# A change to a kernel

A Trainium2 kernel in raw Bass. Each change is traced through the code before it is run; then its result is given, and at the end why.

## The inputs

From the reference program:

~~~python
D_MODEL = 1024
BATCH = 1
SEQ = 256
DEPTH = 2
N_A_LAYERS = DEPTH // 2
N_B_LAYERS = DEPTH - N_A_LAYERS
N_HEADS = 8
HEAD_DIM = D_MODEL // N_HEADS
N_KV_HEADS = 2
HEAD_GROUP = N_HEADS // N_KV_HEADS
KV_DIM = N_KV_HEADS * HEAD_DIM
IDX_HEADS = 4
IDX_DIM = 64
IDX_TOPK_MAX = 256
DSA_Q_BLOCK = 128
MOBA_BLOCK = 256
MOBA_TOPK = 3
MOBA_Q_CHUNK = 16
N_GROUPS = 4
EXPERTS_PER_GROUP = 8
N_EXPERTS = N_GROUPS * EXPERTS_PER_GROUP
TOP_EXPERTS = 2
D_EXPERT = 512
MOE_ROW_BLOCK = 128
PLE_DIM = 256
ALPHA = (2.0 * DEPTH) ** 0.25
BETA = (8.0 * DEPTH) ** -0.25
LN_EPS = 1e-5
A_SPLITS = (D_MODEL, D_MODEL + KV_DIM, D_MODEL + 2 * KV_DIM,
            D_MODEL + 2 * KV_DIM + IDX_HEADS * IDX_DIM,
            D_MODEL + 2 * KV_DIM + IDX_HEADS * IDX_DIM + IDX_DIM)
A_COLS = A_SPLITS[-1] + IDX_HEADS
kernel_name = 'yoco_dsa_moba_hmoe_trunk'
_drawn_inputs = setup_inputs
def setup_inputs(seed: int = 0) -> dict:
    key = jax.random.key(seed)
    ks = jax.random.split(key, 18)
    f32 = jnp.float32
    def nrm(k, shape, scale):
        return jax.random.normal(k, shape, f32) * scale
    a_col_scale = jnp.concatenate([
        jnp.ones((D_MODEL + KV_DIM,), f32),
        jnp.full((KV_DIM,), BETA, f32),
        jnp.ones((A_COLS - D_MODEL - 2 * KV_DIM,), f32)])
    kv_col_scale = jnp.concatenate([jnp.ones((KV_DIM,), f32), jnp.full((KV_DIM,), BETA, f32)])
    return {
        'x': nrm(ks[0], (BATCH, SEQ, D_MODEL), 1.0),
        'p': nrm(ks[1], (DEPTH, BATCH, SEQ, PLE_DIM), 1.0),
        'w_in_a': nrm(ks[2], (N_A_LAYERS, D_MODEL, A_COLS), D_MODEL ** -0.5) * a_col_scale,
        'w_o_a': nrm(ks[3], (N_A_LAYERS, D_MODEL, D_MODEL), BETA * D_MODEL ** -0.5),
        'w_kv_shared': nrm(ks[4], (D_MODEL, 2 * KV_DIM), D_MODEL ** -0.5) * kv_col_scale,
        'w_q_b': nrm(ks[5], (N_B_LAYERS, D_MODEL, D_MODEL), D_MODEL ** -0.5),
        'w_o_b': nrm(ks[6], (N_B_LAYERS, D_MODEL, D_MODEL), BETA * D_MODEL ** -0.5),
        'w_router_group': nrm(ks[7], (DEPTH, D_MODEL, N_GROUPS), D_MODEL ** -0.5),
        'b_router_group': nrm(ks[8], (DEPTH, N_GROUPS), 0.01),
        'w_router_expert': nrm(ks[9], (DEPTH, D_MODEL, N_EXPERTS), D_MODEL ** -0.5),
        'b_router_expert': nrm(ks[10], (DEPTH, N_EXPERTS), 0.01),
        'w_gate': nrm(ks[11], (DEPTH, N_EXPERTS, D_MODEL, D_EXPERT), D_MODEL ** -0.5),
        'w_up': nrm(ks[12], (DEPTH, N_EXPERTS, D_MODEL, D_EXPERT), D_MODEL ** -0.5),
        'w_down': nrm(ks[13], (DEPTH, N_EXPERTS, D_EXPERT, D_MODEL), BETA * D_EXPERT ** -0.5),
        'w_ple': nrm(ks[14], (DEPTH, PLE_DIM, D_MODEL), BETA * PLE_DIM ** -0.5),
        'w_ple_gate': nrm(ks[15], (DEPTH, D_MODEL, D_MODEL), D_MODEL ** -0.5),
        'ln_g': 1.0 + nrm(ks[16], (DEPTH, 3, D_MODEL), 0.02),
        'ln_b': nrm(ks[17], (DEPTH, 3, D_MODEL), 0.02),
    }
def setup_inputs(seed=0):
    import zlib
    import numpy as np
    out = dict(_drawn_inputs(seed))
    spreads = {}
    factors = {'b_router_group': 7.02, 'b_router_expert': 6.751}
    for name, (base, spread) in spreads.items():
        noise = np.random.default_rng([zlib.crc32(name.encode()), seed]).standard_normal(out[name].shape)
        drawn = base * np.exp(spread * noise) if base else spread * noise
        out[name] = jnp.asarray(drawn.astype(out[name].dtype))
    for name, factor in factors.items():
        out[name] = (out[name] * factor).astype(out[name].dtype)
    return out
~~~

## The kernel

This version passes the check below. Parts that the changes do not touch are left out, as marked.

~~~python
from contextlib import ExitStack
import concourse.bass as bass
from concourse import mybir
ALU = mybir.AluOpType
ACT = mybir.ActivationFunctionType
F32 = mybir.dt.float32
I32 = mybir.dt.int32
AX_X = mybir.AxisListType.X
P = 128
T = 256
TB = T // P
D = 1024
KC = D // P
DEPTH = 2
HEADS, KV_HEADS, HD = 8, 2, 128
GROUP = HEADS // KV_HEADS
KV = KV_HEADS * HD
IDX_HEADS, IDX_DIM = 4, 64
TOPK = min(256, T // 4)
NG, EPG = 4, 8
NE = NG * EPG
F = 512
PLE = 256
PC = PLE // P
ALPHA = (2.0 * DEPTH) ** 0.25
EPS = 1e-5
SCALE = HD ** -0.5
NEG = -1e30
TAKEN = -3e38
AW = P + T
BLK = (slice(0, P), slice(P, AW))
# ... lines 32 to 44 left out
IQ0 = D + 2 * KV
IK0 = IQ0 + IDX_HEADS * IDX_DIM
# ... lines 47 to 53 stand in the diff
            return ctx.enter_context(nc.sbuf_tensor(name, shape, dt))
        def sem(name):
            return ctx.enter_context(nc.semaphore(name))
        bank = [ctx.enter_context(nc.psum_tensor(f"bank{i}", [P, 512], F32)) for i in range(8)]
        ring = sb("ring", [P, SLOTS, SLOT])
        h = sb("h", [P, TB, D])
        acc = sb("acc", [P, TB, D])
        hT = sb("hT", [P, KC, T])
        lnp = sb("lnp", [P, 2, D])
        lnrow = sb("lnrow", [1, D])
        scratch = sb("scratch", [P, SCRATCH])
# ... lines 65 to 71 stand in the diff
        dist = sb("dist", [P, AW])
        causal = sb("causal", [P, AW])
        iota = sb("iota", [P, CAP])
# ... lines 75 to 81 stand in the diff
        em = sb("em", [P, TB, NE])
        etmp = sb("etmp", [P, TB, NE])
# ... lines 84 to 89 left out
        at = [0]
        def view(n):
            at[0] += n
            assert at[0] <= SCRATCH
            return scratch[:, at[0] - n:at[0]]
        qT = view(HEADS * T).rearrange("p (h t) -> p h t", h=HEADS)
        kT = view(KV_HEADS * T).rearrange("p (h t) -> p h t", h=KV_HEADS)
        v = view(TB * KV).rearrange("p (b c) -> p b c", b=TB)
        iqT = view(2 * T).rearrange("p (h t) -> p h t", h=2)
        ikT = view(T)
        iw = view(TB * IDX_HEADS).rearrange("p (b h) -> p b h", b=TB)
# ... lines 101 to 110 stand in the diff
        pick = view(TB * P).rearrange("p (b e s) -> p b e s", b=TB, e=LANES)
        wpick = view(TB * P).rearrange("p (b e s) -> p b e s", b=TB, e=LANES)
# ... lines 113 to 118 left out
        at[0] = 0
        gate = view(4 * 512).rearrange("p (n c) -> p n c", n=4)
        gated = view(4 * 512).rearrange("p (n c) -> p n c", n=4)
        at[0] = 0
        psb = view(DEPTH * TB * PLE).rearrange("p (l b c) -> p l b c", l=DEPTH, b=TB)
        x_in, small_in, p_in = sem("x_in"), sem("small_in"), sem("p_in")
# ... lines 125 to 137 stand in the diff
        ple_dot, gate_dot, gate_sig = sem("ple_dot"), sem("gate_dot"), sem("gate_sig")
        mix_dot, out_sent = sem("mix_dot"), sem("out_sent")
        class Attention:
# ... lines 141 to 146 stand in the diff
                self.relued = sem(f"relued_{layer}")
                self.qk = sem(f"qk_{layer}")
                self.logits = sem(f"logits_{layer}")
                self.peak = sem(f"peak_{layer}")
                self.exps = sem(f"exps_{layer}")
                self.normed = sem(f"normed_{layer}")
                self.p_turn = sem(f"p_turn_{layer}")
                self.probT_ready = sem(f"probT_ready_{layer}")
                self.pv = sem(f"pv_{layer}")
                self.o_copied = sem(f"o_copied_{layer}")
# ... lines 157 to 173 left out
        attn = [Attention(layer) for layer in range(DEPTH)]
# ... lines 175 to 186 left out
        A_IDX = 0
        W_KV, W_Q, W_O, W_PLE = (1, 9), (2, 10), (4, 12), (6, 14)
        BEFORE = (6, 14, len(dense))
        TURN = BEFORE[0] % SLOTS
        assert all(n % SLOTS == TURN for n in BEFORE[:DEPTH]) and len(dense) - BEFORE[1] <= SLOTS
        def dense_slot(j):
            return ring[:, j % SLOTS, 0:dense[j][1] * dense[j][2]].rearrange("p (k n) -> p k n", n=dense[j][2])
        def dense_here(eng, j):
            eng.wait_ge(dense_landed[j % SLOTS], 16 * (j // SLOTS + 1))
# ... lines 196 to 208 left out
        def passes(eng, layer, group, new_round=None):
# ... lines 210 to 227 left out
        def _(sp):
            def load_dense(j):
                sp.dma_start(dense_slot(j), dense[j][0]).then_inc(dense_landed[j % SLOTS], 16)
            def load_expert(S, layer, first_group, c):
# ... lines 232 to 237 left out
                else:
                    r0 = (j - 2 * GATE_CHUNKS) * P
# ... lines 240 to 246 stand in the diff
                for c in range(SLOTS):
                    j = BEFORE[layer] + c - SLOTS
                    if j >= 0:
                        sp.wait_ge(dense_used, j + 1)
                    load_expert(S, layer, 0, c)
                with sp.Fori(0, NGRP // 2 - 1) as i:
                    for c in range(SLOTS, SLOTS + PAIR):
                        sp.wait_ge(S.used, i * PAIR + (c - SLOTS + 1))
# ... lines 255 to 260 left out
                with sp.If(top > CAP):
                    sp.wait_ge(S.used, NGRP * GCH)
                    sp.sem_inc(M.used, SLOTS)
                    with sp.Fori(0, ROUNDS - 1) as r:
                        with sp.Fori(0, NGRP // 2) as i:
                            for c in range(PAIR):
                                sp.wait_ge(M.used, r * (NGRP * GCH) + i * PAIR + (c + 1))
                                load_expert(M, layer, i * 2, c)
                    sp.wait_ge(M.used, SLOTS + (ROUNDS - 1) * NGRP * GCH)
# ... lines 270 to 276 stand in the diff
                           allow_small_or_imprecise_dtypes=True).then_inc(consts_ready, 1)
            nc.gpsimd.iota(dist[:, BLK[1]], [[1, T]], base=-P, channel_multiplier=-1,
# ... lines 279 to 283 left out
            nc.gpsimd.memset(ones[:, :], 1.0).then_inc(consts_ready, 1)
            for n in range(3 * DEPTH):
                for k, par in enumerate((ln_g, ln_b)):
                    rows = 2 * n + k
                    if rows:
                        pool.wait_ge(lnp_ready, rows)
# ... lines 290 to 312 stand in the diff
                    nc.scalar.copy(iqT, bank[4][:, :].rearrange("p (h t) -> p h t", h=2)).then_inc(A.idx_copied, 1)
                    nc.scalar.copy(ikT, bank[5][:, 0:T]).then_inc(A.idx_copied, 1)
# ... lines 315 to 358 stand in the diff
                act.wait_ge(r_exp_in, 2 * layer + 2)
                nc.scalar.activation(small[:, 40:42], small[:, 40:42], ACT.Exp).then_inc(r_exp, 1)
            def expert_group(S, n, g, turn, q, round_=None):
# ... lines 362 to 366 left out
                nc.scalar.activation(sig, bank[2][:, :], ACT.Sigmoid).then_inc(S.sigmoid, 1)
                act.wait_ge(S.mturn, n + 1)
                nc.scalar.copy(midT, bank[6][:, :].rearrange("p (c s) -> p c s", c=DOWN_CHUNKS)).then_inc(S.midT, 1)
# ... lines 370 to 401 stand in the diff
            V = nc.vector
            def link(ins):
# ... lines 404 to 433 stand in the diff
                    for n in range(IDX_HEADS):
                        if b == 0:
                            dve.wait_ge(A.relued, n + 1)
# ... lines 437 to 444 left out
                link(V.tensor_tensor(pen, pen, causal[:, :], ALU.add))
            def attention(layer, A):
# ... lines 447 to 493 stand in the diff
                    each = [P, TB, width]
                    link(V.tensor_tensor(tmp, values, wide(peak.unsqueeze(2), each), ALU.is_equal))
# ... lines 496 to 499 left out
                V.tensor_tensor(gtmp[:, :, :], g, wide(small[:, 34:36].unsqueeze(2), [P, TB, NG]),
                                ALU.subtract).then_inc(r_exp_in, 1)
# ... lines 502 to 530 left out
            def expert_group(S, n, g, turn, q, round_=None):
# ... lines 532 to 547 left out
                for k in range(4):
                    dve.wait_ge(S.comb, n * 4 + (k + 1))
                    a = acc[:, k // 2, (k % 2) * 512:(k % 2 + 1) * 512]
                    V.tensor_tensor(a, a, bank[k][:, :], ALU.add).then_inc(S.added, 1)
            def next_round(done):
                V.tensor_scalar(rank[:, :, :], rank[:, :, :], -float(CAP), None, ALU.add).then_inc(done, 1)
            dve.wait_ge(consts_ready, 5)
            link(V.tensor_scalar(ident[:, :], dist[:, BLK[0]], 0.0, None, ALU.is_equal))
# ... lines 556 to 610 stand in the diff
                    ins = mm(o, hT[:, k, b * P:(b + 1) * P], w[:, k, c0:c0 + n], start=(k == 0), stop=(k == KC - 1))
                return ins
            def index_scores(A):
                dense_here(pe, A_IDX)
# ... lines 615 to 695 stand in the diff
                mm(bank[5][:, NE:2 * NE], ones[:, :], assign[:, 0, :], start=True, stop=False)
                mm(bank[5][:, NE:2 * NE], tri[:, :], assign[:, 1, :], start=False, stop=True)
                for b in range(TB):
                    ins = mm(bank[5][:, 2 * NE:3 * NE], ones[:, :], assign[:, b, :], start=(b == 0), stop=(b == 1))
                ins.then_inc(ranked, 1)
            def expert_group(S, n, g, turn, q, round_=None):
# ... lines 702 to 745 left out
                for k in range(4):
                    b, half_ = k // 2, k % 2
# ... lines 748 to 795 stand in the diff
        arrays[f"in_{name}"] = a
        args.append(nc.dram_tensor(f"in_{name}", a.shape, mybir.dt.from_np(a.dtype), kind="ExternalInput").ap())
# ... lines 798 to 801 left out
~~~

## The check

Each version is built for the chip and then run in the instruction-level simulator with its race detector on. The run must end, and the outputs must be finite and agree with the reference within bounds. A version can fail by a data race, a semaphore race, a deadlock, NaN or inf, wrong values, a read of memory that it has not written, or a refusal by the build. The simulator fills memory that was never written with NaN and refuses most reads of bytes that still belong to an earlier tile.

## Change 1, to the kernel above

~~~diff
--- before.py
+++ after.py
@@ -47,7 +47,7 @@
 IW0 = IK0 + IDX_DIM
 A_COLS = IW0 + IDX_HEADS
 IDXW = A_COLS - IQ0
-def trunk(nc, x, p, w_in_a, w_o_a, w_kv, w_q_b, w_o_b, w_rg, b_rg, w_re, b_re,
+def trunk(nc, x, p, w_in_a, w_o_a, w_kv, w_q_b, w_o_b, w_router, b_router,
           w_gate, w_up, w_down, w_ple, w_pg, ln_g, ln_b, out):
     with ExitStack() as ctx:
         def sb(name, shape, dt=F32):
@@ -65,7 +65,6 @@
         pT = sb("pT", [P, DEPTH, PC, T])
         wr = sb("wr", [P, DEPTH, KC, NG + NE])
         brow = sb("brow", [1, DEPTH, NG + NE])
-        br = sb("br", [P, DEPTH, NG + NE])
         ident = sb("ident", [P, P])
         tri = sb("tri", [P, P])
         ones = sb("ones", [P, P])
@@ -75,7 +74,7 @@
         rev = sb("rev", [P, NE])
         small = sb("small", [P, 64])
         stats = sb("stats", [P, TB, 2, 6])
-        mv = sb("mv", [P, TB, 5])
+        mv = sb("mv", [P, TB, 4])
         lg = sb("lg", [P, TB, NG + NE])
         gsel = sb("gsel", [P, TB, NG])
         gtmp = sb("gtmp", [P, TB, NG])
@@ -101,10 +100,10 @@
         score = view(AW)
         pen = view(AW)
         bias = view(2 * AW).rearrange("p (n c) -> p n c", n=2)
-        prob = view(3 * AW).rearrange("p (n c) -> p n c", n=3)
-        probT = view(2 * AW).rearrange("p (n c) -> p n c", n=2)
+        prob = view(2 * AW).rearrange("p (n c) -> p n c", n=2)
+        probT = view(AW)
         top8 = view(8)
-        at[0] -= 7 * AW + 8
+        at[0] -= 5 * AW + 8
         relu = view(4 * AW).rearrange("p (n c) -> p n c", n=4)
         at[0] = 0
         xgT = view(KC * P).rearrange("p (k s) -> p k s", k=KC)
@@ -125,13 +124,11 @@
         row_in, lnp_ready = sem("row_in"), sem("lnp_ready")
         vs = sem("vector_step")
         consts_ready = sem("consts_ready")
-        bias_dot = sem("bias_dot")
         dense_landed = [sem(f"dense_landed{i}") for i in range(SLOTS)]
         dense_used = sem("dense_used")
         h_ready, turned = sem("h_ready"), sem("turned")
-        hT_a, hT_v = sem("hT_by_scalar"), sem("hT_by_vector")
+        hT_ready = sem("hT_ready")
         p_turned, pT_ready = sem("p_turned"), sem("pT_ready")
-        ln_stats, ln_scaled = sem("ln_stats"), sem("ln_scaled")
         routed, router_dot, ranked = sem("routed"), sem("router_dot"), sem("ranked")
         r_exp_in, r_exp = sem("router_exp_in"), sem("router_exp")
         max_ready = sem("max_ready")
@@ -141,6 +138,7 @@
             def __init__(self, layer):
                 self.idx_copied = sem(f"idx_copied_{layer}")
                 self.k_dot = sem(f"k_dot_{layer}")
+                self.q_dot = sem(f"q_dot_{layer}")
                 self.kv_copied = sem(f"kv_copied_{layer}")
                 self.q_copied = sem(f"q_copied_{layer}")
                 self.rel_dot = sem(f"rel_dot_{layer}")
@@ -240,7 +238,15 @@
                     src = w_down[layer, bass.ds(e0, LANES), r0:r0 + P, :].rearrange("e p n -> p e n")
                 dst = ring[:, (TURN + c) % SLOTS, :].rearrange("p (e n) -> p e n", e=LANES)
                 sp.dma_start(dst, src).then_inc(S.landed[(TURN + c) % SLOTS], 16)
-            for j in range(BEFORE[0]):
+            for b in range(TB):
+                sp.dma_start(h[:, b, :], x[0, b * P:(b + 1) * P, :]).then_inc(x_in, 16)
+            load_dense(A_IDX)
+            load_dense(W_KV[0])
+            sp.dma_start(wr[:, :, :, :], w_router).then_inc(small_in, 16)
+            sp.dma_start(brow[0:1, :, :], b_router).then_inc(small_in, 16)
+            for layer in range(DEPTH):
+                sp.dma_start(psb[:, layer, :, :], p[layer, 0, :, :].rearrange("(b p) c -> p b c", p=P)).then_inc(p_in, 16)
+            for j in range(W_Q[0], BEFORE[0]):
                 load_dense(j)
             for layer in range(DEPTH):
                 S, M = main[layer], more[layer]
@@ -270,7 +276,7 @@
                 for j in range(BEFORE[layer], BEFORE[layer + 1]):
                     sp.wait_ge(S.used, NGRP * GCH - SLOTS + j - BEFORE[layer] + 1)
                     load_dense(j)
-            sp.wait_ge(out_sent, 16 * TB)
+            sp.wait_ge(out_sent, 16 * 2 * TB)
         @block.gpsimd
         def _(pool):
             nc.gpsimd.iota(dist[:, BLK[0]], [[1, P]], base=0, channel_multiplier=-1,
@@ -290,23 +296,16 @@
                     pool.dma_start(lnrow[0:1, :], par[n // 3, n % 3:n % 3 + 1, :]).then_inc(row_in, 16)
                     pool.wait_ge(row_in, 16 * (rows + 1))
                     if n and k == 0:
-                        pool.wait_ge(h_ready, TB * n)
+                        pool.wait_ge(h_ready, 4 * n)
                     nc.gpsimd.partition_broadcast(lnp[:, k, :], lnrow[0:1, :]).then_inc(lnp_ready, 1)
         @block.scalar
         def _(act):
-            for b in range(TB):
-                act.dma_start(h[:, b, :], x[0, b * P:(b + 1) * P, :]).then_inc(x_in, 16)
-            for layer in range(DEPTH):
-                act.dma_start(psb[:, layer, :, :], p[layer, 0, :, :].rearrange("(b p) c -> p b c", p=P)).then_inc(p_in, 16)
-                act.dma_start(wr[:, layer, :, 0:NG], w_rg[layer].rearrange("(k p) n -> p k n", p=P)).then_inc(small_in, 16)
-                act.dma_start(wr[:, layer, :, NG:], w_re[layer].rearrange("(k p) n -> p k n", p=P)).then_inc(small_in, 16)
-            act.dma_start(brow[0:1, :, 0:NG], b_rg.rearrange("(a l) n -> a l n", a=1)).then_inc(small_in, 16)
-            act.dma_start(brow[0:1, :, NG:], b_re.rearrange("(a l) n -> a l n", a=1)).then_inc(small_in, 16)
             def copy_hT(event, first_bank):
-                for b in range(TB):
-                    act.wait_ge(turned, 4 * event + 2 * b + 1)
-                    nc.scalar.copy(hT[:, 0:4, b * P:(b + 1) * P],
-                                   bank[first_bank + 2 * b][:, :].rearrange("p (k t) -> p k t", k=4)).then_inc(hT_a, 1)
+                for m in range(4):
+                    b, j = divmod(m, 2)
+                    act.wait_ge(turned, 4 * event + m + 1)
+                    nc.scalar.copy(hT[:, 4 * j:4 * j + 4, b * P:(b + 1) * P],
+                                   bank[first_bank + m][:, :].rearrange("p (k t) -> p k t", k=4)).then_inc(hT_ready, 1)
             def attention(layer, A):
                 if layer == 0:
                     act.wait_ge(dense_used, A_IDX + 1)
@@ -315,44 +314,45 @@
                     nc.scalar.mul(iw, bank[5][:, T:T + TB * IDX_HEADS].rearrange("p (b h) -> p b h", b=TB),
                                   IDX_HEADS ** -0.5).then_inc(A.idx_copied, 1)
                     for n in range(IDX_HEADS):
-                        act.wait_ge(A.rel_dot, n + 1)
-                        nc.scalar.activation(relu[:, n, :], bank[4 + n][:, 0:AW], ACT.Relu,
+                        act.wait_ge(A.rel_dot, n // 2 + 1)
+                        nc.scalar.activation(relu[:, n, :], bank[n][:, 0:AW], ACT.Relu,
                                              scale=IDX_DIM ** -0.5).then_inc(A.relued, 1)
-                kb = 4 if layer == 0 else 6
                 act.wait_ge(A.k_dot, 1)
-                nc.scalar.copy(kT, bank[kb][:, :].rearrange("p (h t) -> p h t", h=2)).then_inc(A.kv_copied, 1)
+                nc.scalar.copy(kT, bank[6][:, :].rearrange("p (h t) -> p h t", h=2)).then_inc(A.kv_copied, 1)
                 act.wait_ge(dense_used, W_KV[layer] + 1)
-                nc.scalar.copy(v, bank[kb + 1][:, :].rearrange("p (b c) -> p b c", b=TB)).then_inc(A.kv_copied, 1)
-                for n in range(HEADS // 2):
-                    act.wait_ge(dense_used, W_Q[layer] + n // 2 + 1)
-                    nc.scalar.copy(qT[:, 2 * n:2 * n + 2, :],
-                                   bank[n][:, :].rearrange("p (h t) -> p h t", h=2)).then_inc(A.q_copied, 1)
+                nc.scalar.copy(v, bank[7][:, :].rearrange("p (b c) -> p b c", b=TB)).then_inc(A.kv_copied, 1)
+                if layer == 0:
+                    for n in range(DEPTH):
+                        act.wait_ge(p_turned, n + 1)
+                        nc.scalar.copy(pT[:, n, :, :], bank[4 + n][:, :].rearrange("p (k t) -> p k t", k=PC)).then_inc(pT_ready, 1)
+                def copy_q(n):
+                    if n % 4 < 3:
+                        act.wait_ge(A.q_dot, n // 4 * 3 + n % 4 + 1)
+                    else:
+                        act.wait_ge(dense_used, W_Q[layer] + n // 4 + 1)
+                    nc.scalar.copy(qT[:, n, :], bank[n % 4][:, 0:T]).then_inc(A.q_copied, 1)
                 def exps(n):
                     act.wait_ge(A.peak, 2 * n + 2)
                     for b in range(TB):
-                        nc.scalar.activation(prob[:, n % 3, BLK[b]], prob[:, n % 3, BLK[b]], ACT.Exp,
+                        nc.scalar.activation(prob[:, n % 2, BLK[b]], prob[:, n % 2, BLK[b]], ACT.Exp,
                                              bias=small[:, 2 * n + b:2 * n + b + 1],
                                              accum_out=small[:, 16 + 2 * n + b:17 + 2 * n + b]).then_inc(A.exps, 1)
-                def copies(n):
+                def copy_out(n):
+                    act.wait_ge(A.pv, n + 1)
+                    nc.scalar.copy(hT[:, n, :], bank[7][:, 0:T]).then_inc(A.o_copied, 1)
+                for n in range(4):
+                    copy_q(n)
+                exps(0)
+                for n in range(HEADS):
+                    if n:
+                        copy_out(n - 1)
+                    if n + 1 < HEADS:
+                        exps(n + 1)
+                    if n < 4:
+                        copy_q(4 + n)
                     act.wait_ge(A.p_turn, n + 1)
-                    if n >= 2:
-                        act.wait_ge(A.pv, n - 1)
-                    nc.scalar.copy(probT[:, n % 2, :], bank[4 + n % 2][:, 0:AW]).then_inc(A.probT_ready, 1)
-                def outs(n):
-                    act.wait_ge(A.pv, n + 1)
-                    nc.scalar.copy(hT[:, n, :], bank[6 + n % 2][:, 0:T]).then_inc(A.o_copied, 1)
-                for n in range(HEADS + 2):
-                    if n < HEADS:
-                        exps(n)
-                    if 1 <= n <= HEADS:
-                        copies(n - 1)
-                    if n >= 2:
-                        outs(n - 2)
-            def layer_norm(n):
-                for b in range(TB):
-                    act.wait_ge(ln_stats, TB * n + b + 1)
-                    nc.scalar.activation(h[:, b, :], acc[:, b, :], ACT.Identity, bias=mv[:, b, 3:4],
-                                         scale=mv[:, b, 2:3]).then_inc(ln_scaled, 1)
+                    nc.scalar.copy(probT, bank[6][:, 0:AW]).then_inc(A.probT_ready, 1)
+                copy_out(HEADS - 1)
             def router(layer):
                 act.wait_ge(r_exp_in, 2 * layer + 1)
                 nc.scalar.activation(gtmp[:, :, :], gtmp[:, :, :], ACT.Exp).then_inc(r_exp, 1)
@@ -370,32 +370,26 @@
                 down_done(act, S, n)
                 for k in range(2):
                     nc.scalar.copy(y[:, k * 512:(k + 1) * 512], bank[4 + k][:, :]).then_inc(S.y, 1)
-            act.wait_ge(p_turned, DEPTH)
-            for layer in range(DEPTH):
-                nc.scalar.copy(pT[:, layer, :, :], bank[6 + layer][:, :].rearrange("p (k t) -> p k t", k=PC)).then_inc(pT_ready, 1)
             copy_hT(0, 0)
             for layer in range(DEPTH):
                 attention(layer, attn[layer])
-                layer_norm(3 * layer)
                 copy_hT(1 + 3 * layer, 0)
                 router(layer)
                 passes(act, layer, expert_group)
-                layer_norm(3 * layer + 1)
                 copy_hT(2 + 3 * layer, 4)
-                for k in range(2):
-                    for b in range(TB):
-                        if b == 0:
-                            act.wait_ge(gate_dot, 2 * layer + k + 1)
-                        else:
-                            act.wait_ge(dense_used, W_PLE[layer] + k + 2)
-                        n = 2 * k + b
-                        nc.scalar.activation(gate[:, n, :], bank[4 + n][:, :], ACT.Sigmoid).then_inc(gate_sig, 1)
-                layer_norm(3 * layer + 2)
+                for m in range(4):
+                    if m < 2:
+                        act.wait_ge(gate_dot, 2 * layer + m + 1)
+                    else:
+                        act.wait_ge(dense_used, W_PLE[layer] + m)
+                    nc.scalar.activation(gate[:, m, :], bank[4 + m][:, :], ACT.Sigmoid).then_inc(gate_sig, 1)
                 if layer + 1 < DEPTH:
                     copy_hT(3 + 3 * layer, 0)
-            for b in range(TB):
-                act.wait_ge(h_ready, TB * 3 * DEPTH - TB + b + 1)
-                act.dma_start(out[0, b * P:(b + 1) * P, :], h[:, b, :]).then_inc(out_sent, 16)
+            for m in range(4):
+                b, j = divmod(m, 2)
+                act.wait_ge(h_ready, 4 * (3 * DEPTH - 1) + m + 1)
+                act.dma_start(out[0, b * P:(b + 1) * P, j * 512:(j + 1) * 512],
+                              h[:, b, j * 512:(j + 1) * 512]).then_inc(out_sent, 16)
         @block.vector
         def _(dve):
             steps = [0]
@@ -404,30 +398,23 @@
                 steps[0] += 1
                 ins.then_inc(vs, 1)
                 dve.wait_ge(vs, steps[0])
-            def copy_hT(event, first_bank):
-                for b in range(TB):
-                    dve.wait_ge(turned, 4 * event + 2 * b + 2)
-                    V.tensor_copy(hT[:, 4:8, b * P:(b + 1) * P],
-                                  bank[first_bank + 2 * b + 1][:, :].rearrange("p (k t) -> p k t", k=4)).then_inc(hT_v, 1)
-            def sum_block(b):
-                for k in range(2):
-                    link(V.bn_stats(stats[:, b, k, :], acc[:, b, k * 512:(k + 1) * 512]))
+            def stats_of(b, j):
+                link(V.bn_stats(stats[:, b, j, :], acc[:, b, j * 512:(j + 1) * 512]))
+            def layer_norm(n, b):
+                mean, var, dev, step = (mv[:, b, i:i + 1] for i in range(4))
                 link(V.bn_aggr(mv[:, b, 0:2], stats[:, b, :, :]))
-                var, dev, tmp = mv[:, b, 1:2], mv[:, b, 2:3], mv[:, b, 4:5]
                 link(V.tensor_scalar(var, var, EPS, None, ALU.add))
-                link(V.tensor_scalar(tmp.bitcast(I32), var.bitcast(I32), 1, None, ALU.logical_shift_right))
-                link(V.tensor_scalar(dev.bitcast(I32), tmp.bitcast(I32), -1.0, float(0x5F3759DF), ALU.mult, ALU.add))
+                link(V.tensor_scalar(step.bitcast(I32), var.bitcast(I32), 1, None, ALU.logical_shift_right))
+                link(V.tensor_scalar(dev.bitcast(I32), step.bitcast(I32), -1.0, float(0x5F3759DF), ALU.mult, ALU.add))
                 for _ in range(3):
-                    link(V.scalar_tensor_tensor(tmp, dev, var, dev, ALU.mult, ALU.mult))
-                    link(V.tensor_scalar(tmp, tmp, -0.5, 1.5, ALU.mult, ALU.add))
-                    link(V.tensor_tensor(dev, dev, tmp, ALU.mult))
-                V.scalar_tensor_tensor(mv[:, b, 3:4], mv[:, b, 0:1], -1.0, mv[:, b, 2:3], ALU.mult, ALU.mult).then_inc(ln_stats, 1)
-            def layer_norm(n):
+                    link(V.scalar_tensor_tensor(step, dev, var, dev, ALU.mult, ALU.mult))
+                    link(V.tensor_scalar(step, step, -0.5, 1.5, ALU.mult, ALU.add))
+                    link(V.tensor_tensor(dev, dev, step, ALU.mult))
                 dve.wait_ge(lnp_ready, 2 * n + 2)
-                for b in range(TB):
-                    dve.wait_ge(ln_scaled, TB * n + b + 1)
-                    link(V.tensor_tensor(h[:, b, :], h[:, b, :], lnp[:, 0, :], ALU.mult))
-                    V.tensor_tensor(h[:, b, :], h[:, b, :], lnp[:, 1, :], ALU.add).then_inc(h_ready, 1)
+                for j in range(2):
+                    c = slice(j * 512, (j + 1) * 512)
+                    link(V.scalar_tensor_tensor(h[:, b, c], acc[:, b, c], mean, lnp[:, 0, c], ALU.subtract, ALU.mult))
+                    V.scalar_tensor_tensor(h[:, b, c], h[:, b, c], dev, lnp[:, 1, c], ALU.mult, ALU.add).then_inc(h_ready, 1)
             def pick_keys(A):
                 dve.wait_ge(A.idx_copied, 3)
                 for b in range(TB):
@@ -447,47 +434,43 @@
                 if layer == 0:
                     pick_keys(A)
                 mask = pen if layer == 0 else causal[:, :]
-                def logits(n):
+                def softmax(n):
                     link(V.scalar_tensor_tensor(bias[:, n % 2, :], dist[:, :], 2.0 ** -(8 * (n + 1) / HEADS), mask,
                                                 ALU.mult, ALU.add))
                     dve.wait_ge(A.qk, n + 1)
-                    if n >= 3:
-                        dve.wait_ge(A.p_turn, n - 2)
-                    V.scalar_tensor_tensor(prob[:, n % 3, :], bank[n % 4][:, 0:AW], SCALE, bias[:, n % 2, :],
+                    if n >= 2:
+                        dve.wait_ge(A.p_turn, n - 1)
+                    V.scalar_tensor_tensor(prob[:, n % 2, :], bank[4 + n % 2][:, 0:AW], SCALE, bias[:, n % 2, :],
                                            ALU.mult, ALU.add).then_inc(A.logits, 1)
                     dve.wait_ge(A.logits, n + 1)
                     for b in range(TB):
-                        V.tensor_reduce(small[:, 2 * n + b:2 * n + b + 1], prob[:, n % 3, BLK[b]], AX_X, ALU.max,
+                        V.tensor_reduce(small[:, 2 * n + b:2 * n + b + 1], prob[:, n % 2, BLK[b]], AX_X, ALU.max,
                                         negate=True).then_inc(A.peak, 1)
-                def norms(n):
                     dve.wait_ge(A.exps, 2 * n + 2)
                     link(V.reciprocal(small[:, 32:34], small[:, 16 + 2 * n:18 + 2 * n]))
                     for b in range(TB):
-                        V.tensor_scalar(prob[:, n % 3, BLK[b]], prob[:, n % 3, BLK[b]], small[:, 32 + b:33 + b], None,
+                        V.tensor_scalar(prob[:, n % 2, BLK[b]], prob[:, n % 2, BLK[b]], small[:, 32 + b:33 + b], None,
                                         ALU.mult).then_inc(A.normed, 1)
                     dve.wait_ge(A.normed, 2 * n + 2)
-                for n in range(HEADS + 1):
-                    if n < HEADS:
-                        logits(n)
-                    if n:
-                        norms(n - 1)
-                for k in range(2):
-                    for b in range(TB):
+                for n in range(HEADS):
+                    softmax(n)
+                for b in range(TB):
+                    for j in range(2):
                         if b == 0:
-                            dve.wait_ge(mix_dot, 2 * layer + k + 1)
+                            dve.wait_ge(mix_dot, 2 * layer + j + 1)
                         else:
-                            dve.wait_ge(dense_used, W_O[layer] + k + 1)
-                        link(V.scalar_tensor_tensor(acc[:, b, k * 512:(k + 1) * 512], h[:, b, k * 512:(k + 1) * 512],
-                                                    ALPHA, bank[2 * k + b][:, :], ALU.mult, ALU.add))
-                        if k == 1:
-                            sum_block(b)
+                            dve.wait_ge(dense_used, W_O[layer] + j + 1)
+                        link(V.scalar_tensor_tensor(acc[:, b, j * 512:(j + 1) * 512], h[:, b, j * 512:(j + 1) * 512],
+                                                    ALPHA, bank[2 * b + j][:, :], ALU.mult, ALU.add))
+                        stats_of(b, j)
+                    layer_norm(3 * layer, b)
             def wide(a, shape):
                 return a.broadcast_to(shape)
             def router(layer):
                 full = [P, TB, NE]
                 dve.wait_ge(router_dot, layer + 1)
-                link(V.tensor_tensor(lg[:, :, :], bank[4][:, 0:TB * (NG + NE)].rearrange("p (b n) -> p b n", b=TB),
-                                     wide(br[:, layer:layer + 1, :], [P, TB, NG + NE]), ALU.add))
+                dve.wait_ge(h_ready, 4 * (3 * layer + 1))
+                link(V.tensor_copy(lg[:, :, :], bank[4][:, 0:TB * (NG + NE)].rearrange("p (b n) -> p b n", b=TB)))
                 g, e = lg[:, :, 0:NG], lg[:, :, NG:]
                 def argmax(values, onehot, tmp, width, peak):
                     link(V.tensor_reduce(peak, values, AX_X, ALU.max))
@@ -556,55 +539,46 @@
             link(V.tensor_scalar(tri[:, :], dist[:, BLK[0]], 0.0, None, ALU.is_gt))
             V.tensor_scalar(causal[:, :], dist[:, :], 0.0, NEG, ALU.is_gt, ALU.mult).then_inc(consts_ready, 1)
             dve.wait_ge(consts_ready, 6)
-            dve.wait_ge(bias_dot, 1)
-            link(V.tensor_copy(br[:, :, :], bank[5][:, 0:DEPTH * (NG + NE)].rearrange("p (l n) -> p l n", l=DEPTH)))
-            copy_hT(0, 0)
             for layer in range(DEPTH):
                 attention(layer, attn[layer])
-                layer_norm(3 * layer)
-                copy_hT(1 + 3 * layer, 0)
                 router(layer)
                 passes(dve, layer, expert_group, next_round)
                 for b in range(TB):
-                    sum_block(b)
-                layer_norm(3 * layer + 1)
-                copy_hT(2 + 3 * layer, 4)
-                for k in range(2):
-                    for b in range(TB):
-                        n = 2 * k + b
-                        dve.wait_ge(gate_sig, 4 * layer + n + 1)
-                        if n < 3:
-                            dve.wait_ge(ple_dot, 3 * layer + n + 1)
+                    for j in range(2):
+                        stats_of(b, j)
+                    layer_norm(3 * layer + 1, b)
+                for b in range(TB):
+                    for j in range(2):
+                        m = 2 * b + j
+                        dve.wait_ge(gate_sig, 4 * layer + m + 1)
+                        if m < 3:
+                            dve.wait_ge(ple_dot, 3 * layer + m + 1)
                         else:
                             dve.wait_ge(dense_used, W_PLE[layer] + 1)
-                        link(V.tensor_tensor(gated[:, n, :], bank[n][:, :], gate[:, n, :], ALU.mult))
-                        dve.wait_ge(h_ready, TB * (3 * layer + 2))
-                        link(V.scalar_tensor_tensor(acc[:, b, k * 512:(k + 1) * 512], h[:, b, k * 512:(k + 1) * 512],
-                                                    ALPHA, gated[:, n, :], ALU.mult, ALU.add))
-                        if k == 1:
-                            sum_block(b)
-                layer_norm(3 * layer + 2)
-                if layer + 1 < DEPTH:
-                    copy_hT(3 + 3 * layer, 0)
+                        link(V.tensor_tensor(gated[:, m, :], bank[m][:, :], gate[:, m, :], ALU.mult))
+                        dve.wait_ge(h_ready, 4 * (3 * layer + 1) + m + 1)
+                        link(V.scalar_tensor_tensor(acc[:, b, j * 512:(j + 1) * 512], h[:, b, j * 512:(j + 1) * 512],
+                                                    ALPHA, gated[:, m, :], ALU.mult, ALU.add))
+                        stats_of(b, j)
+                    layer_norm(3 * layer + 2, b)
         @block.tensor
         def _(pe):
             mm, transpose = nc.tensor.matmul, nc.tensor.transpose
-            def turn(event, first_bank):
-                for b in range(TB):
+            def turn(event, first_bank, b):
+                for j in range(2):
                     if event == 0:
                         pe.wait_ge(x_in, 16 * TB)
                     else:
-                        pe.wait_ge(h_ready, TB * (event - 1) + b + 1)
-                    for k in range(KC):
-                        ins = transpose(bank[first_bank + 2 * b + k // 4][:, (k % 4) * P:(k % 4 + 1) * P],
-                                        h[:, b, k * P:(k + 1) * P], ident[:, :])
-                        if k % 4 == 3:
-                            ins.then_inc(turned, 1)
-                pe.wait_ge(hT_a, TB * (event + 1))
-                pe.wait_ge(hT_v, TB * (event + 1))
-            def columns(o, w, c0, n):
+                        pe.wait_ge(h_ready, 4 * (event - 1) + 2 * b + j + 1)
+                    for k in range(4):
+                        ins = transpose(bank[first_bank + 2 * b + j][:, k * P:(k + 1) * P],
+                                        h[:, b, (4 * j + k) * P:(4 * j + k + 1) * P], ident[:, :])
+                    ins.then_inc(turned, 1)
+            def turned_here(event, b):
+                pe.wait_ge(hT_ready, 4 * event + 2 * b + 2)
+            def columns(o, w, c0, n, tokens=slice(0, T)):
                 for k in range(KC):
-                    ins = mm(o, w[:, k, c0:c0 + n], hT[:, k, :], start=(k == 0), stop=(k == KC - 1))
+                    ins = mm(o, w[:, k, c0:c0 + n], hT[:, k, tokens], start=(k == 0), stop=(k == KC - 1))
                 return ins
             def rows(o, w, b, c0, n):
                 for k in range(KC):
@@ -615,81 +589,114 @@
                 w = dense_slot(A_IDX)
                 for n in range(2):
                     columns(bank[4][:, n * T:(n + 1) * T], w, n * P, P)
-                for n in range(2):
-                    columns(bank[5][n * IDX_DIM:(n + 1) * IDX_DIM, 0:T], w, IK0 - IQ0, IDX_DIM)
+                for k in range(KC):
+                    for n in range(2):
+                        mm(bank[5][n * IDX_DIM:(n + 1) * IDX_DIM, 0:T], w[:, k, IK0 - IQ0:IW0 - IQ0], hT[:, k, :],
+                           start=(k == 0), stop=(k == KC - 1))
                 for b in range(TB):
                     ins = rows(bank[5][:, T + b * IDX_HEADS:T + (b + 1) * IDX_HEADS], w, b, IW0 - IQ0, IDX_HEADS)
                 ins.then_inc(dense_used, 1)
                 pe.wait_ge(A.idx_copied, 3)
-                for n in range(IDX_HEADS):
-                    part = slice(IDX_DIM * (n % 2), IDX_DIM * (n % 2 + 1))
+                for n in range(0, IDX_HEADS, 2):
                     for b in range(TB):
-                        ins = mm(bank[4 + n][:, BLK[b]], iqT[part, n // 2, b * P:(b + 1) * P],
-                                 ikT[part, 0:P * (b + 1)], start=True, stop=True)
+                        for i in range(2):
+                            part = slice(IDX_DIM * i, IDX_DIM * (i + 1))
+                            ins = mm(bank[n + i][:, BLK[b]], iqT[part, n // 2, b * P:(b + 1) * P],
+                                     ikT[part, 0:P * (b + 1)], start=True, stop=True)
                     ins.then_inc(A.rel_dot, 1)
-                pe.wait_ge(A.relued, 2)
-            def attention(layer, A):
+            def turn_p():
+                pe.wait_ge(p_in, 16 * DEPTH)
+                for layer in range(DEPTH):
+                    for k in range(PC):
+                        for b in range(TB):
+                            ins = transpose(bank[4 + layer][:, k * T + b * P:k * T + (b + 1) * P],
+                                            psb[:, layer, b, k * P:(k + 1) * P], ident[:, :])
+                    ins.then_inc(p_turned, 1)
+            def attention(layer, A, event):
                 if layer == 0:
+                    for b in range(TB):
+                        turned_here(event, b)
                     index_scores(A)
-                kb = 4 if layer == 0 else 6
-                dense_here(pe, W_KV[layer])
-                w = dense_slot(W_KV[layer])
-                for n in range(KV_HEADS):
-                    ins = columns(bank[kb][:, n * T:(n + 1) * T], w, n * P, P)
-                ins.then_inc(A.k_dot, 1)
-                for b in range(TB):
-                    ins = rows(bank[kb + 1][:, b * KV:(b + 1) * KV], w, b, KV, KV)
+                j = W_KV[layer]
+                dense_here(pe, j)
+                w = dense_slot(j)
+                for b in range(TB):
+                    tokens = slice(b * P, (b + 1) * P)
+                    turned_here(event, b)
+                    for n in range(KV_HEADS):
+                        ins = columns(bank[6][:, n * T + b * P:n * T + (b + 1) * P], w, n * P, P, tokens)
+                    if b == TB - 1:
+                        ins.then_inc(A.k_dot, 1)
+                    ins = rows(bank[7][:, b * KV:(b + 1) * KV], w, b, KV, KV)
                 ins.then_inc(dense_used, 1)
-                for n in range(HEADS):
+                if layer == 0:
+                    turn_p()
+                    pe.wait_ge(A.relued, IDX_HEADS)
+                def project_q(n):
                     j = W_Q[layer] + n // 4
                     if n % 4 == 0:
                         dense_here(pe, j)
-                    ins = columns(bank[n // 2][:, (n % 2) * T:(n % 2 + 1) * T], dense_slot(j), (n % 4) * P, P)
-                    if n % 4 == 3:
-                        ins.then_inc(dense_used, 1)
-                pe.wait_ge(A.kv_copied, 2)
-                pe.wait_ge(A.q_copied, HEADS // 2)
+                    if n >= 4:
+                        pe.wait_ge(A.q_copied, n - 3)
+                    ins = columns(bank[n % 4][:, 0:T], dense_slot(j), (n % 4) * P, P)
+                    ins.then_inc(dense_used if n % 4 == 3 else A.q_dot, 1)
                 def qk(n):
-                    if n >= 4:
-                        pe.wait_ge(A.logits, n - 3)
+                    pe.wait_ge(A.q_copied, n + 1)
+                    if n >= 2:
+                        pe.wait_ge(A.logits, n - 1)
                     for b in range(TB):
-                        ins = mm(bank[n % 4][:, BLK[b]], qT[:, n, b * P:(b + 1) * P],
+                        ins = mm(bank[4 + n % 2][:, BLK[b]], qT[:, n, b * P:(b + 1) * P],
                                  kT[:, n // GROUP, 0:P * (b + 1)], start=True, stop=True)
                     ins.then_inc(A.qk, 1)
                 def turn_prob(n):
                     pe.wait_ge(A.normed, 2 * n + 2)
-                    if n >= 2:
-                        pe.wait_ge(A.probT_ready, n - 1)
+                    if n:
+                        pe.wait_ge(A.probT_ready, n)
                     for k in range(3):
-                        ins = transpose(bank[4 + n % 2][:, k * P:(k + 1) * P], prob[:, n % 3, k * P:(k + 1) * P], ident[:, :])
+                        ins = transpose(bank[6][:, k * P:(k + 1) * P], prob[:, n % 2, k * P:(k + 1) * P], ident[:, :])
                     ins.then_inc(A.p_turn, 1)
                 def pv(n):
                     pe.wait_ge(A.probT_ready, n + 1)
-                    if n >= 2:
-                        pe.wait_ge(A.o_copied, n - 1)
-                    o, hd = bank[6 + n % 2], slice(n // GROUP * HD, (n // GROUP + 1) * HD)
-                    mm(o[:, 0:T], v[:, 0, hd], probT[:, n % 2, 0:T], start=True, stop=False)
-                    mm(o[:, P:T], v[:, 1, hd], probT[:, n % 2, T:AW], start=False, stop=True).then_inc(A.pv, 1)
-                for n in range(3):
-                    qk(n)
-                for n in range(HEADS + 1):
-                    if n < HEADS:
-                        turn_prob(n)
-                    if n + 3 < HEADS:
-                        qk(n + 3)
+                    if n:
+                        pe.wait_ge(A.o_copied, n)
+                    o, hd = bank[7], slice(n // GROUP * HD, (n // GROUP + 1) * HD)
+                    mm(o[:, 0:T], v[:, 0, hd], probT[:, 0:T], start=True, stop=False)
+                    mm(o[:, P:T], v[:, 1, hd], probT[:, T:AW], start=False, stop=True).then_inc(A.pv, 1)
+                def mix(m, heads):
+                    b, half_ = divmod(m, 2)
+                    dense_here(pe, W_O[layer] + half_)
+                    for n in heads:
+                        pe.wait_ge(A.o_copied, n + 1)
+                        ins = mm(bank[m][:, :], hT[:, n, b * P:(b + 1) * P], dense_slot(W_O[layer] + half_)[:, n, :],
+                                 start=(n == 0), stop=(n == HEADS - 1))
+                    return ins
+                for n in range(4):
+                    project_q(n)
+                pe.wait_ge(A.kv_copied, 2)
+                if layer == 0:
+                    pe.wait_ge(pT_ready, DEPTH)
+                qk(0)
+                for n in range(HEADS):
+                    if n + 1 < HEADS:
+                        qk(n + 1)
                     if n:
                         pv(n - 1)
-                pe.wait_ge(A.o_copied, HEADS)
-                for k in range(2):
-                    j = W_O[layer] + k
-                    dense_here(pe, j)
-                    for b in range(TB):
-                        rows(bank[2 * k + b][:, :], dense_slot(j), b, 0, 512).then_inc((mix_dot, dense_used)[b], 1)
-            def router(layer):
-                for b in range(TB):
+                    if n < 4:
+                        project_q(4 + n)
+                    else:
+                        pe.wait_ge(A.q_copied, n + 1)
+                        mix(n - 4, range(4))
+                    turn_prob(n)
+                pv(HEADS - 1)
+                for m in range(4):
+                    mix(m, range(4, HEADS)).then_inc((mix_dot, dense_used)[m // 2], 1)
+            def router(layer, event):
+                for b in range(TB):
+                    turned_here(event, b)
+                    o = bank[4][:, b * (NG + NE):(b + 1) * (NG + NE)]
                     for k in range(KC):
-                        ins = mm(bank[4][:, b * (NG + NE):(b + 1) * (NG + NE)], hT[:, k, b * P:(b + 1) * P],
-                                 wr[:, layer, k, :], start=(k == 0), stop=(k == KC - 1))
+                        mm(o, hT[:, k, b * P:(b + 1) * P], wr[:, layer, k, :], start=(k == 0), stop=False)
+                    ins = mm(o, ones[0:1, :], brow[0:1, layer, :], start=False, stop=True)
                 ins.then_inc(router_dot, 1)
                 pe.wait_ge(routed, layer + 1)
                 mm(bank[5][:, 0:NE], tri[:, :], assign[:, 0, :], start=True, stop=True)
@@ -748,48 +755,45 @@
                     mm(bank[k][:, :], pickT[:, b * P:(b + 1) * P], y[:, half_ * 512:(half_ + 1) * 512],
                        start=True, stop=True).then_inc(S.comb, 1)
             pe.wait_ge(consts_ready, 6)
-            pe.wait_ge(small_in, 16 * (2 * DEPTH + 2))
-            mm(bank[5][:, 0:DEPTH * (NG + NE)], ones[0:1, :], brow[0:1, :, :].rearrange("p l n -> p (l n)"),
-               start=True, stop=True).then_inc(bias_dot, 1)
-            pe.wait_ge(p_in, 16 * DEPTH)
+            for b in range(TB):
+                turn(0, 0, b)
             for layer in range(DEPTH):
-                for k in range(PC):
-                    for b in range(TB):
-                        ins = transpose(bank[6 + layer][:, k * T + b * P:k * T + (b + 1) * P],
-                                        psb[:, layer, b, k * P:(k + 1) * P], ident[:, :])
-                ins.then_inc(p_turned, 1)
-            pe.wait_ge(pT_ready, DEPTH)
-            turn(0, 0)
-            for layer in range(DEPTH):
-                attention(layer, attn[layer])
-                turn(1 + 3 * layer, 0)
-                router(layer)
+                event = 3 * layer
+                attention(layer, attn[layer], event)
+                pe.wait_ge(small_in, 32)
+                for b in range(TB):
+                    turn(event + 1, 0, b)
+                router(layer, event + 1)
                 passes(pe, layer, expert_group)
                 dense_here(pe, W_PLE[layer])
-                for k in range(2):
-                    for b in range(TB):
-                        for c in range(PC):
-                            ins = mm(bank[2 * k + b][:, :], pT[:, layer, c, b * P:(b + 1) * P],
-                                     dense_slot(W_PLE[layer])[:, c, k * 512:(k + 1) * 512], start=(c == 0), stop=(c == PC - 1))
-                        if k * TB + b < 3:
-                            ins.then_inc(ple_dot, 1)
-                        else:
-                            ins.then_inc(dense_used, 1)
-                turn(2 + 3 * layer, 4)
-                for k in range(2):
-                    j = W_PLE[layer] + 1 + k
-                    dense_here(pe, j)
-                    for b in range(TB):
-                        rows(bank[4 + 2 * k + b][:, :], dense_slot(j), b, 0, 512).then_inc((gate_dot, dense_used)[b], 1)
+                for m in range(4):
+                    b, j = divmod(m, 2)
+                    for c in range(PC):
+                        ins = mm(bank[m][:, :], pT[:, layer, c, b * P:(b + 1) * P],
+                                 dense_slot(W_PLE[layer])[:, c, j * 512:(j + 1) * 512], start=(c == 0), stop=(c == PC - 1))
+                    ins.then_inc(ple_dot if m < 3 else dense_used, 1)
+                turn(event + 2, 4, 0)
+                for b in range(TB):
+                    turned_here(event + 2, b)
+                    for j in range(2):
+                        dense_here(pe, W_PLE[layer] + 1 + j)
+                        rows(bank[4 + 2 * b + j][:, :], dense_slot(W_PLE[layer] + 1 + j), b, 0, 512)\
+                            .then_inc((gate_dot, dense_used)[b], 1)
+                        if b == 0 and j == 0:
+                            turn(event + 2, 4, 1)
+                    if layer + 1 < DEPTH and b == 1:
+                        turn(event + 3, 0, 0)
                 if layer + 1 < DEPTH:
-                    turn(3 + 3 * layer, 0)
-INPUTS = ["x", "p", "w_in_a", "w_o_a", "w_kv_shared", "w_q_b", "w_o_b", "w_router_group", "b_router_group",
-          "w_router_expert", "b_router_expert", "w_gate", "w_up", "w_down", "w_ple", "w_ple_gate", "ln_g", "ln_b"]
+                    turn(event + 3, 0, 1)
+INPUTS = ["x", "p", "w_in_a", "w_o_a", "w_kv_shared", "w_q_b", "w_o_b", "w_router", "b_router", "w_gate", "w_up", "w_down", "w_ple", "w_ple_gate", "ln_g", "ln_b"]
 def kernel(**inputs):
     import numpy as np
     import concourse.bacc as bacc
     from concourse.bass_utils import run_bass_kernel_spmd
     nc = bacc.Bacc("TRN2", target_bir_lowering=False, num_devices=1)
+    w = np.concatenate([inputs["w_router_group"], inputs["w_router_expert"]], axis=2)
+    inputs["w_router"] = w.reshape(DEPTH, KC, P, NG + NE).transpose(2, 0, 1, 3)
+    inputs["b_router"] = np.concatenate([inputs["b_router_group"], inputs["b_router_expert"]], axis=1)[None]
     arrays, args = {}, []
     for name in INPUTS:
         a = np.ascontiguousarray(inputs[name])
~~~

### Trace

1. Hunks in order.
- Signature and `INPUTS`: `w_router`, `b_router` replace four router inputs, concatenated on the host. `br` is gone, and `mv` shrinks from 5 to 4 columns.
- Views: `prob` 3 to 2 slots, `probT` 2 to 1, the rewind 7*AW+8 to 5*AW+8.
- Semaphores: `bias_dot`, `hT_a`, `hT_v`, `ln_stats`, `ln_scaled` leave; `hT_ready`, `q_dot` arrive.
- sync: takes over the x, router and p loads; the `out_sent` total becomes 64.
- gpsimd: waits `h_ready` 4*n.
- scalar: all four `hT` copies, K/V from banks 6/7, per-head `copy_q`, `copy_out` into `hT`, output DMAs in halves.
- vector: layer norm wholly here, `softmax(n)` serial, banks indexed 2*b+j.
- tensor: `turn` per block, `turned_here`, `project_q` spread through the head loop, `mix` split into head halves.

2. Views. After `pen` come bias 2AW, prob 2AW, probT AW and top8 8, which sum to 5AW+8. The rewind returns to the start of `bias`, so `relu` (4AW) covers `bias` and `prob` and misses `top8`. Both are written by vector after `pick_keys` in the same program. The footprint shrinks, so no space question arises.

3. Router operands. `w_router` is reshaped to (128, 2, 8, 36), equal to `wr`; `b_router` is (1, 2, 36), equal to `brow`. Both DMAs land before `pe.wait_ge(small_in, 32)`. The bias enters as `mm(o, ones[0:1, :], brow[0:1, layer, :], start=False, stop=True)`, K=1, output [128, 36], closing a group opened at k=0. The two groups are in disjoint columns of bank 4 and run one after the other. The PSUM page of the Trainium skill says a second `first_mm` clears bits and not data, so the finished first group survives.

4. First turn, event 0. PE transposes `h` into banks 0 to 3 and `turned` reaches 4; scalar copies m=0..3 and `hT_ready` reaches 4. `turned_here(0, 1)` waits 0+2+2=4. The `x_in` total of 32 is waited in full. The index scores then write banks 4 and 5, and after `idx_copied` 3 the rel products go to banks 0 to 3, whose `hT` copies are done. Two row tiles (partitions 0-63 and 64-127) go to banks n and n+1, never to the same bank. `rel_dot` counts 1 and 2; scalar waits n//2+1. In bank 5 the two interleaved k-loops write partitions 0-63 and 64-127, which are different quadrants, so their start flags do not clear each other.

5. p transposes. `psb` lies over scratch 0:1024, under `qT` heads 0 to 3. `copy_q(0)` waits `q_dot` 1, raised by a matmul issued after `turn_p`; the TensorE page states that matmuls start and complete in program order. `pT` copies read banks 4 and 5, and `pe.wait_ge(pT_ready, DEPTH)` precedes `qk(0)`. `relued` 4 is waited before `project_q` overwrites banks 0 to 3. These hold.

6. Counts of `dense_used` and `q_dot`. Layer 0: index 1, KV 2, q head 3 raises 3, q head 7 raises 4, `mix` m=2 and m=3 raise 5 and 6. Vector waits W_O+j+1 = 5 and 6. `q_dot` for n=0,1,2 is 1,2,3 and for n=4,5,6 is 4,5,6, matching `n // 4 * 3 + n % 4 + 1`.

7. Is there a cycle in the head loop? PE at n=0: `qk(0)`, `qk(1)`, `project_q(4)`, `turn_prob(0)`. Scalar: `copy_q(0..3)`, `exps(0)`, then `exps(1)`, `copy_q(4)`, and the `probT` copy. `exps(1)` needs `peak` 4, from `softmax(1)`, which needs `qk` 2 and `exps` 2; both arrive. `turn_prob(0)` needs `normed` 2 from `softmax(0)`. At n=1 PE needs `logits` 1 and `probT_ready` 1, both available. No cycle shows.

8. Slots in the loop. `prob[n % 2]` is rewritten after `p_turn` n-1. The single `probT` is rewritten at n after `copy_out(n - 1)` waited `pv` n on the same engine. Bank 6 is guarded by `probT_ready` n, bank 7 by `o_copied` n, bank 4+n%2 by `logits` n-1. `mix(n - 4)` opens bank n-4 after `q_copied` n+1, when head n has left that bank. Each open mix group has its own bank.

9. `hT` now serves two purposes within the same loop. Who still reads the old contents when the first head output lands there? Writer: `nc.scalar.copy(hT[:, n, :], bank[7][:, 0:T])` in `copy_out(n)`, behind `act.wait_ge(A.pv, n + 1)`. Reader: `project_q(4 + n)`, through `columns`, reads `hT[:, k, tokens]` for all k = 0..7 and all 256 tokens.
PE at n=1 issues `qk(2)`, `pv(0)` (which raises `pv` to 1), then `project_q(5)`, whose only gate is `q_copied` >= 2, already met.
Scalar at n=1 begins with `copy_out(0)`: once `pv` is 1 it writes `hT[:, 0, :]`. Nothing there waits on `q_dot` 5, which `project_q(5)` raises; `copy_q(5)` comes only afterwards on scalar.
So the write of `hT[:, 0, :]` and the k=0 matmul of `project_q(5)` both follow `pv(0)` and neither follows the other. This is an unordered write and read of the same SBUF bytes on two engines.

10. Does a later wait cover it? For n=2, `pv(1)` waits `o_copied` 1, so `project_q(6)` is ordered after `copy_out(0)` and reads chunk 0 as head 0's output rather than the hidden state. Chunk 1 is again unordered, `copy_out(1)` against `project_q(6)`. At n=3 `project_q(7)` reads chunks 0 and 1 replaced and chunk 2 racing. So queries of heads 6 and 7 are also computed from wrong rows, on every schedule. Only `project_q(4)` at n=0 precedes every `pv`.

11. Remaining places. `gated` and `acc` in the PLE stage wait `h_ready` 4*(3*layer+1)+m+1, matching four increments per norm. gpsimd's 4*n covers all of norm n-1 before `lnp` is rewritten. `turn(event + 3, 0, 0)` waits on `h_ready` for the block, raised after vector read banks 0 and 1. Each output DMA waits 4*5+m+1, and four of them give 64. No other fault shows; the expert bodies are left out.

12. Weighing. The build and the first stages should go through. In layer 0, at the second trip of the head loop, `copy_out(0)` and `project_q(5)` meet on `hT[:, 0, :]` with no ordering. The missing order is in the program itself, so a race detector should report it before any output is compared. The wrong queries of heads 6 and 7 would show only at the final comparison. The forecast is a data race on `hT`.

Verdict before the run: it fails with a data race (chance of passing: 3 in 100).

### Result

The version failed with a data race.

~~~text
RaceCondition: Single-core race (core 0)
WRITE(hT) without proper synchronization with prior op READ(hT) which is PE instruction #180, but this WRITE is only synchronized with PE instructions through #179.
Prior Instruction I-3127 :  PE Matmult wait:S[q_copied_0]>=2 out=[dt.float32@bank1_set:[[512, 128], [1, 256]]] in=[dt.float32@hT_set:[[2048, 128], [1, 256]], dt.float32@ring_set+12416:[[32768, 128], [1, 128]]] start_tensor_calc=True stop_tensor_calc=False tile_size=(128, 128) tile_position=(0, 0) 
Current Instruction I-975 : ACT TensorCopy wait:S[pv_0]>=1 out=[dt.float32@hT_set:[[2048, 128], [1, 256]]] in=[dt.float32@bank7_set:[[512, 128], [1, 256]]]  update:S[o_copied_0]++1
~~~

## Trying a fix

Steps 9 and 10 of the trace found this. I-975 is the ACT write `hT[:, n, :]` in `copy_out(0)`, waiting `pv_0` >= 1; I-3127, PE #180, is the k=0 matmul of `project_q(5)`, in bank1 behind `q_copied_0` >= 2. Head outputs need other storage: `qT[:, n, :]`, last read by `qk(n)`, before `pv(n)`.

~~~diff
--- before.py
+++ after.py
@@ -340,5 +340,5 @@
                 def copy_out(n):
                     act.wait_ge(A.pv, n + 1)
-                    nc.scalar.copy(hT[:, n, :], bank[7][:, 0:T]).then_inc(A.o_copied, 1)
+                    nc.scalar.copy(qT[:, n, :], bank[7][:, 0:T]).then_inc(A.o_copied, 1)
                 for n in range(4):
                     copy_q(n)
@@ -668,5 +668,5 @@
                     for n in heads:
                         pe.wait_ge(A.o_copied, n + 1)
-                        ins = mm(bank[m][:, :], hT[:, n, b * P:(b + 1) * P], dense_slot(W_O[layer] + half_)[:, n, :],
+                        ins = mm(bank[m][:, :], qT[:, n, b * P:(b + 1) * P], dense_slot(W_O[layer] + half_)[:, n, :],
                                  start=(n == 0), stop=(n == HEADS - 1))
                     return ins
~~~

`hT` keeps the hidden state until `copy_hT` of the next event, which follows all projections. `qT` has the needed shape and adds no space or semaphore. `copy_out(n)` waits `pv` n+1, behind `qk(n)`, and `mix` waits `o_copied`. Scratch is reused only after `mix`, through the norm and router chain. The remaining risk is a later fault that the race hid, mostly in left-out expert code; a pass is likely. Chance of passing: 88 in 100.

The patched version passed the check.

The pass confirms that moving the head outputs to `qT` removes the race and gives right values in the simulator; the patched version was not run on a chip. It cures the fault, adds no wait and keeps the spread of `project_q` and the split `mix`. Neither hunk was tested alone. The forecast's claim that scratch is reused only after `mix` rests partly on left-out expert lines.

## Why change 1 failed

The rule comes from the kernel's own code: a buffer may be overwritten only where every read of its old contents is ordered before the write, between two engines by a wait, and only when no later read needs those contents. Before the change, all queries were projected and `q_copied` was awaited before the first `pv`, so `hT` was free when head outputs arrived.

A chip would be harmed: the engines run independently, and apart from the race the queries of heads 6 and 7 are computed from replaced rows. Those wrong values were not run.

The trace in hindsight. Step 9 decided it. Step 10's second fault, later queries read from replaced rows, follows from the code; the patched version does not have it, since `hT` is no longer overwritten in the loop. Recounted: `dense_used` 5 and 6, `q_dot` 1 to 6, and the output total 4 × 16 = 64 all hold. One detail of step 11 is false: the `gated` product does not wait on `h_ready`, since `dve.wait_ge(h_ready, 4 * (3 * layer + 1) + m + 1)` stands after it and gates the `acc` update that reads `h`; nothing in the forecast rests on it. Step 11 left the expert bodies unseen; the passing run, with the same lines there, settles that doubt for the simulator only.

To carry over. When a projection is moved into a loop that also overwrites that projection's input buffer, check for each trip that the write is ordered after every earlier read of the bytes it replaces, and that no later read, in that trip or another, still needs the old contents.
